# A change to a kernel

A Trainium2 kernel in raw Bass for eight cores. Each change is traced through the code before it is run; then its result is given, and at the end why.

## The inputs

From the reference program:

~~~python
D_MODEL = 1024
BATCH = 1
SEQ = 1024
DEPTH = 2
GRID_W = 64
CTX_LEN = 256
N_MIXERS = 4
ATT_HEADS = 8
ATT_DK = 64
ATT_DV = 2 * ATT_DK
ATT_QK_WIDTH = ATT_HEADS * 2 * ATT_DK
ATT_WIDTH = ATT_HEADS * ATT_DV
Q_BLOCK = 128
ROPE_BASE = 10000.0
CONF_WIDTH = D_MODEL
CONF_KW = 31
SC_WIDTH = D_MODEL
SC_KW = 3
POOL_WIDTH = D_MODEL
POOL_WINDOWS = (2, 4, 8, 16)
POOL_GROUP = POOL_WIDTH // len(POOL_WINDOWS)
DEEPNORM_ALPHA = (2 * DEPTH) ** 0.25
DEEPNORM_BETA = (8 * DEPTH) ** -0.25
LN_EPS = 1e-5
kernel_name = "hybrid_interleaved_diffusion_block"
_drawn_inputs = setup_inputs
def setup_inputs(seed: int = 0) -> dict:
    key = jax.random.key(seed)
    ks = iter(jax.random.split(key, 64))
    nrm = lambda shape, s: jax.random.normal(next(ks), shape, jnp.float32) * s
    nA, nB, nC, nD = (_layers_of_kind(k) for k in range(N_MIXERS))
    D = D_MODEL
    return {
        "x": nrm((BATCH, SEQ, D), 1.0),
        "c": nrm((BATCH, D), 1.0),
        "ctx": nrm((BATCH, CTX_LEN, D), 1.0),
        "c_ctx": nrm((D,), 1.0),
        "mod_w": nrm((DEPTH, D, 3 * D), D ** -0.5),
        "mod_b": nrm((DEPTH, 3 * D), 0.02),
        "ln_g": 1.0 + nrm((DEPTH, D), 0.05),
        "ln_b": nrm((DEPTH, D), 0.02),
        "attn_w_in": nrm((nA, D, 2 * ATT_QK_WIDTH + 2 * ATT_WIDTH), D ** -0.5),
        "attn_w_out": nrm((nA, ATT_WIDTH, D), ATT_WIDTH ** -0.5 * DEEPNORM_BETA),
        "attn_lambda_q1": nrm((nA, ATT_DK), 0.1),
        "attn_lambda_k1": nrm((nA, ATT_DK), 0.1),
        "attn_lambda_q2": nrm((nA, ATT_DK), 0.1),
        "attn_lambda_k2": nrm((nA, ATT_DK), 0.1),
        "attn_subln_g": 1.0 + nrm((nA, ATT_DV), 0.05),
        "conf_w_in": nrm((nB, D, 3 * CONF_WIDTH), D ** -0.5),
        "conf_dw_w": nrm((nB, CONF_KW, CONF_WIDTH), CONF_KW ** -0.5),
        "conf_dw_b": nrm((nB, CONF_WIDTH), 0.02),
        "conf_ln_g": 1.0 + nrm((nB, CONF_WIDTH), 0.05),
        "conf_ln_b": nrm((nB, CONF_WIDTH), 0.02),
        "conf_w_out": nrm((nB, CONF_WIDTH, D), CONF_WIDTH ** -0.5 * DEEPNORM_BETA),
        "sc_w_in": nrm((nC, D, 4 * SC_WIDTH), D ** -0.5),
        "sc_conv_w": nrm((nC, SC_KW, SC_WIDTH), SC_KW ** -0.5),
        "sc_w_out": nrm((nC, SC_WIDTH, D), SC_WIDTH ** -0.5 * DEEPNORM_BETA),
        "pool_w_in": nrm((nD, D, 2 * POOL_WIDTH), D ** -0.5),
        "pool_w_group": nrm((nD, len(POOL_WINDOWS), POOL_GROUP, POOL_GROUP), POOL_GROUP ** -0.5),
        "pool_scale": 1.0 + nrm((nD, POOL_WIDTH), 0.1),
        "pool_w_out": nrm((nD, POOL_WIDTH, D), POOL_WIDTH ** -0.5 * DEEPNORM_BETA),
    }
def setup_inputs(seed=0):
    import zlib
    import numpy as np
    out = dict(_drawn_inputs(seed))
    spreads = {}
    factors = {'mod_b': 5.643,
     'attn_lambda_q1': 200.0,
     'attn_lambda_q2': 45.952,
     'attn_lambda_k2': 23.464,
     'attn_subln_g': 8.0,
     'conf_dw_b': 8.0,
     'conf_ln_g': 8.0,
     'conf_ln_b': 29.984}
    for name, (base, spread) in spreads.items():
        noise = np.random.default_rng([zlib.crc32(name.encode()), seed]).standard_normal(out[name].shape)
        drawn = base * np.exp(spread * noise) if base else spread * noise
        out[name] = __import__('jax').numpy.asarray(drawn.astype(out[name].dtype))
    for name, factor in factors.items():
        out[name] = (out[name] * factor).astype(out[name].dtype)
    return out
~~~

## The kernel

This version passes the check below. Parts that the changes do not touch are left out, as marked.

~~~python
import math
from contextlib import ExitStack
import concourse.bass as bass
from concourse import mybir
F32 = mybir.dt.float32
F32R = mybir.dt.float32r
ALU = mybir.AluOpType
ACT = mybir.ActivationFunctionType
AX = mybir.AxisListType
CORES = 8
P = 128
D = 1024
KT = D // P
L = 1024
LC = 256
LT = L + LC
HEADS = 8
DK = 64
DV = 128
BANK = 512
KEYT = LT // P
CONF_KW = 31
PAD = (CONF_KW - 1) // 2
OWN = L // CORES
WIN = OWN + 2 * PAD
QROWS = WIN // 2
# ... lines 27 to 30 left out
RMS_SHRINK = 2.0 ** -30
MASK_HALF_SWAP = list(range(16, 32)) + list(range(16))
V_MODB, V_LNG, V_LNB, V_DWB, V_CLNG, V_CLNB, V_SUBG = 0, 48, 64, 80, 88, 96, 104
V_N = 105
PAIR = 2 * DV
VHALF = KEYT // 2
VRING = 3 * VHALF
SCORES = 4
OUT_BANKS = (0, 1, 2, 5)
T_GROUPS = [(0, 3), (3, 3), (6, 3), (9, 1)]
LATE_MOD = [(0, j) for j in range(2 * KT, 3 * KT)] + [(1, j) for j in range(3 * KT)]
MOD_PER_SLOT = 5
# ... lines 43 to 51 stand in the diff
        self.nc, self.stack, self.tag = nc, stack, tag
        self.sem_stack = stack if sems is None else sems
    def sb(self, name, shape, dt=F32):
        return self.stack.enter_context(self.nc.sbuf_tensor(f"{self.tag}_{name}", shape, dt))
# ... lines 56 to 59 left out
    def sems(self, names):
        return [self.sem(n) for n in names.split()]
class Keep:
    pass
# ... lines 64 to 75 stand in the diff
    return 1 if h == 1 else h // 2 if h % 2 == 0 and h > 2 else 0
def kv_order():
    order = [("k", 0), ("v", 0, 0), ("v", 0, 1), ("k", 1)]
    for h in range(1, HEADS):
        if values_due(h):
            order += [("v", values_due(h), 0), ("v", values_due(h), 1)]
        if h < HEADS - 1:
            order.append(("k", h + 1))
    return order
def attention(nc, io, keep, ps, sems):
    UNITS, KV = unit_order(), kv_order()
    RING = 3
    FIRST_RING = 2 * RING
# ... lines 89 to 91 left out
    with ExitStack() as stack:
        m = Memory(nc, stack, "at", sems)
# ... lines 94 to 108 left out
        turned = m.sb("turned", [P, LT])
        rope_q = m.sb("rope_q", [P, 2, WIN])
# ... lines 111 to 114 left out
        row_c = m.sb("row_c", [P, D])[:]
# ... lines 116 to 118 left out
        mean_w = m.sb("mean_w", [P, P])
        c_cols = m.sb("c_cols", [P, KT, 2])
        shift = m.sb("shift", [P, KT, 2])
        mod0 = m.sb("mod0", [P, KT, 2, 2])
        lam_in = m.sb("lam_in", [P, 4, DK])
        lam = m.sb("lam", [P, 6])
# ... lines 125 to 130 left out
        with ExitStack() as early:
            more_unit = Memory(nc, early, "st").sb("more_unit", [P, RING, D])
        prob = m.sb("prob", [P, 3, LT])
        a_t = m.sb("a_t", [P, 2, 3 * WIN])
        rope = keep.work.rearrange("p (a n) -> p a n", a=2)
        res = keep.res
        row_ctx = v[:, 0:D // PAIR, :].rearrange("p a n -> p (a n)")
# ... lines 138 to 151 stand in the diff
            "k_ready k_copied k_swapped k_sin k_cos k_roped k_hi_done k_lo_done")
        (v_ready, v_copied) = m.sems("v_ready v_copied")
        (q_ready, q_copied, q_swapped, q_mul, q_roped, q_hi_done, q_lo_done) = m.sems(
            "q_ready q_copied q_swapped q_mul q_roped q_hi_done q_lo_done")
        (s_ready, peak_done, exp_done, weighed, scaled, diff_done) = m.sems(
            "s_ready peak_done exp_done weighed scaled diff_done")
        (t_ready, t_copied_act, t_copied_dve, pv_step, sq_done, mean_ready, std_done, rms_done, normed) = m.sems(
            "t_ready t_copied_act t_copied_dve pv_step sq_done mean_ready std_done rms_done normed")
        z_ready, z_done, late_silu, early_gated, gated, last_gated = m.sems(
            "z_ready z_done late_silu early_gated gated last_gated")
        gate_done = m.sem("gate_done")
        keep.v_ready, keep.z_done, keep.gate_done = v_ready, z_done, gate_done
# ... lines 164 to 168 left out
        def first_tile(kt, which):
            n = 2 * kt + 1 - which
            slot = n % FIRST_RING
            return unit[:, slot, :] if slot < RING else more_unit[:, slot - RING, :]
        def wait_first(eng, kt, which):
# ... lines 174 to 180 stand in the diff
            return (p * KEYT + tile) % VRING
    def on_sync(sp):
        def load_first(kt, which):
            n = 2 * kt + 1 - which
            if n >= FIRST_RING:
                old = kt - FIRST_RING // 2
# ... lines 187 to 194 stand in the diff
            n = at_unit[u]
            if n < RING:
# ... lines 197 to 204 stand in the diff
                    sp.wait_ge(mod_used, old[1] + 1)
                elif old[0] == "q":
                    sp.wait_ge(q_ready, old[1] + 1)
                else:
                    sp.wait_ge(z_ready, old[1] + 1)
            src = {"mod": lambda: io["mod_t"][u[1]], "q": lambda: io["w_f"][u[1]],
                   "z": lambda: io["w_f"][HEADS + u[1]]}[u[0]]()
            sp.dma_start(unit[:, n % RING, :], src).then_inc(unit_in[n % RING], 16)
        def load_kv(u):
            n = at_kv[u]
            if n >= 2:
                sp.wait_ge(kv_lo, n - 1)
            src = io["w_k"][u[1]] if u[0] == "k" else io["w_v"][u[1], u[2]]
            sp.dma_start(kv_raw[:, n % 2, :], src).then_inc(kv_in[n % 2], 16)
        sp.dma_start(c_cols[:], io["c_cols"]).then_inc(c_in, 16)
# ... lines 220 to 246 stand in the diff
            for n in late_mods(h):
                if n == late_mods(h)[0] + 2:
                    if h == 1:
                        load_kv(("v", 1, 1))
                    if h < HEADS - 1:
# ... lines 252 to 259 stand in the diff
        for t in range(EARLY_Z, HEADS):
            load_unit(("z", t))
    def on_tensor(pe):
        def key_step(kt):
            w = slice(kt * P, (kt + 1) * P)
            for part, (wt, h) in enumerate(((wk_hi, h_hi), (wk_hi, h_lo), (wk_lo, h_hi))):
                for bank, at, n in ((3, 0, BANK), (4, BANK, BANK), (5, L, LC)):
                    last = nc.tensor.matmul(ps[:, bank, 0:n], wt[:, w], h[:, kt, at:at + n],
                                            start=(kt == 0 and part == 0), stop=(kt == KT - 1 and part == 2))
            return last
        def value_step(kt, tile, out, opens=True):
            cols = slice(kt % 4 * PAIR, (kt % 4 + 1) * PAIR)
            tok = slice(tile * P, (tile + 1) * P)
            for part, (h, w) in enumerate(((h_hi, wv_hi), (h_hi, wv_lo), (h_lo, wv_hi))):
                last = nc.tensor.matmul(out, h[:, kt, tok], w[:, kt // 4, cols],
                                        start=(kt == 0 and part == 0 and opens), stop=(kt == KT - 1 and part == 2),
                                        skip_group_check=not opens)
            return last
        def window_product(out, u, src):
            wait_unit(pe, u)
            for kt in range(KT):
                last = nc.tensor.matmul(out, unit_tile(u)[:, kt * P:(kt + 1) * P], src[:, kt, :],
                                        start=kt == 0, stop=kt == KT - 1)
            return last
        def scores(g, s, banks=(0, 1, 2), free=None):
# ... lines 285 to 295 left out
            for bank, at, n in zip(banks, (0, BANK, L), (BANK, BANK, LC)):
                for first, q in ((True, q_a), (False, q_b)):
                    last = nc.tensor.matmul(ps[0:QROWS, bank, 0:n], q[:, mp, rows], k_s[:, mp, at:at + n],
# ... lines 299 to 304 left out
        def transposes(g, tg):
            at, n = T_GROUPS[tg]
# ... lines 307 to 311 left out
            for k in range(n):
                for i in range(2):
                    last = nc.tensor.transpose(
                        ps[:, 3 + tg % 2, k * WIN + i * QROWS:k * WIN + (i + 1) * QROWS],
                        prob[0:QROWS, i, (at + k) * P:(at + k + 1) * P], ident[0:QROWS, 0:QROWS])
            last.then_inc(t_ready, 1)
        def product_v(g, tg):
            at, n = T_GROUPS[tg]
            pe.wait_ge(t_copied_act if tg % 2 == 0 else t_copied_dve, 2 * g + tg // 2 + 1)
            for k in range(n):
                key = at + k
                cols = slice(g % 2 * DV, (g % 2 + 1) * DV)
                last = nc.tensor.matmul(ps[:, 7, 0:WIN], v[:, v_slot(g // 2, key), cols],
                                        a_t[:, tg % 2, k * WIN:(k + 1) * WIN],
                                        start=key == 0, stop=key == KEYT - 1)
            last.then_inc(pv_step, 1)
        def attend(g, before=None, between=None, late=None):
            if before is not None:
                before()
            if g + 1 < HEADS:
                queries(g + 1)
            transposes(g, 0)
            transposes(g, 1)
            if between is not None:
                between()
# ... lines 337 to 343 stand in the diff
                pe.wait_ge(v_copied, 3 * (g + 1) + 1)
            product_v(g, 1)
            transposes(g, 3)
            if late is not None:
                late()
            if g % 2 == 0 and g > 0:
                pe.wait_ge(v_copied, 3 * (g + 1) + 2)
            product_v(g, 2)
            if g % 2 == 0 and g > 0:
                pe.wait_ge(v_copied, 3 * (g + 1) + 3)
            product_v(g, 3)
        def queries(h):
# ... lines 356 to 362 stand in the diff
            bank, tiles = value_bank(h, f), ((0, 1), (2, 3), (4,))[f]
# ... lines 364 to 371 stand in the diff
            else:
                pe.wait_ge(v_copied, 3 * h + (1 if f == 2 else 0))
            for n, tile in enumerate(tiles):
                for kt in range(KT):
                    last = value_step(kt, half * VHALF + tile, ps[:, bank, n * PAIR:(n + 1) * PAIR])
            last.then_inc(v_ready, 1)
        def early_z(t):
# ... lines 379 to 435 stand in the diff
                scores(g, s)
                if s == 0 and g > 0:
                    mean(g - 1)
# ... lines 439 to 445 stand in the diff
                for kt in KEY_STEPS[s]:
# ... lines 447 to 455 stand in the diff
        def late_z(t):
            bank = 6 if t % 2 == 1 else 7
            if t == EARLY_Z:
                pe.wait_ge(v_copied, 3 * HEADS)
            elif t == EARLY_Z + 1:
                pe.wait_ge(normed, g)
            else:
                pe.wait_ge(z_done, t - 1)
            window_product(ps[:, bank, 0:WIN], ("z", t), h_win).then_inc(z_ready, 1)
        scores(g, 0, LAST_BANKS[0])
        mean(g - 1)
        pe.wait_ge(q_copied, HEADS)
        pe.wait_ge(v_copied, 3 * HEADS)
# ... lines 469 to 480 left out
        pe.wait_ge(z_done, HEADS - 1)
# ... lines 482 to 488 left out
    def on_scalar(act):
# ... lines 490 to 518 left out
        def value_copy(h, f):
            act.wait_ge(v_ready, 3 * h + f + 1)
            if h > 2:
                act.wait_ge(pv_step, 4 * (h - 1))
            tile, n = ((0, 2), (2, 2), (4, 1))[f]
            to = v_slot(h // 2, h % 2 * VHALF + tile)
            bank = value_bank(h, f)
            nc.scalar.activation(v[:, to:to + n, :], ps[:, bank, 0:n * PAIR].rearrange("p (t c) -> p t c", t=n),
                                 ACT.Copy).then_inc(v_copied, 1)
        def query_copy(h):
            act.wait_ge(q_ready, h + 1)
            if h > 0:
                act.wait_ge(q_roped, h)
            nc.scalar.activation(q_raw[:], ps[:, 5, 0:WIN], ACT.Copy, scale=DK ** -0.5).then_inc(q_copied, 1)
        def query_high(h):
            act.wait_ge(q_roped, h + 1)
            if h > 0:
                act.wait_ge(s_ready, 4 * h)
            for q, to, mp in ((q_a, 0, 0), (q_a, 1, 1), (q_b, 1, 0), (q_b, 0, 1)):
                nc.scalar.activation(q[to * DK:(to + 1) * DK, mp, :], q_turned[mp * DK:(mp + 1) * DK, :],
                                     ACT.Copy).then_inc(q_hi_done, 1)
        def last_exponential(s):
# ... lines 541 to 547 left out
            nc.scalar.activation(into, ps[0:QROWS, first:first + 3, :].rearrange("p b n -> p (b n)")[:, 0:LT], ACT.Exp,
                                 bias=peak[0:QROWS, s:s + 1],
                                 accum_out=total[0:QROWS, s:s + 1]).then_inc(exp_done, 1)
# ... lines 551 to 556 left out
        def exponential(g, s):
# ... lines 558 to 563 left out
            nc.scalar.activation(prob[0:QROWS, buf, :],
                                 ps[0:QROWS, 0:3, :].rearrange("p b n -> p (b n)")[:, 0:LT], ACT.Exp,
                                 bias=peak[0:QROWS, s:s + 1],
                                 accum_out=total[0:QROWS, s:s + 1]).then_inc(exp_done, 1)
        def copy_transposed(g, tg):
            n = T_GROUPS[tg][1]
            act.wait_ge(t_ready, 4 * g + tg + 1)
            if tg >= 2:
                act.wait_ge(pv_step, 4 * g + tg - 1)
            elif g > 0:
                act.wait_ge(pv_step, 4 * g)
            nc.scalar.activation(a_t[:, tg % 2, 0:n * WIN], ps[:, 3 + tg % 2, 0:n * WIN],
                                 ACT.Copy).then_inc(t_copied_act, 1)
# ... lines 577 to 581 left out
        def root(g):
# ... lines 583 to 585 left out
            nc.scalar.activation(rms[:], ps[:, 7, WIN:2 * WIN], ACT.Sqrt, bias=eps_shrunk[:],
                                 scale=RMS_SHRINK).then_inc(std_done, 1)
        def filler(h, f):
            if h > 2:
                value_copy(h, f)
# ... lines 591 to 614 stand in the diff
            act.wait_ge(x_in[kt], 16)
            for a, cols in ((0, slice(0, L)), (1, slice(L, LT))):
                nc.scalar.activation(x_t[:, kt, cols], x_t[:, kt, cols], ACT.Identity, scale=mod0[:, kt, 1, a:a + 1],
                                     bias=mod0[:, kt, 0, a:a + 1]).then_inc(h_done, 1)
# ... lines 619 to 644 stand in the diff
                root(g - 1)
            for s in range(SCORES):
                exponential(g, s)
                if s == 0 and values_due(h):
                    for half in range(2):
                        split_high(("v", values_due(h), half))
            key_copy(h)
            if h < HEADS - 1:
                split_high(("k", h + 1))
            filler(h, 0)
# ... lines 655 to 666 stand in the diff
        root(g - 1)
        last_exponential(0)
        last_exponential(1)
# ... lines 670 to 674 left out
        copy_transposed(g, 0)
        late = (HEADS - 1 - EARLY_Z) * WIN
        act.wait_ge(z_done, HEADS - 1)
        nc.scalar.activation(z_s[:, 0:late], z_s[:, 0:late], ACT.Silu).then_inc(late_silu, 1)
        copy_transposed(g, 2)
        late_z_copy(HEADS - 1)
        act.wait_ge(z_done, HEADS)
        nc.scalar.activation(z_s[:, late:late + WIN], z_s[:, late:late + WIN], ACT.Silu).then_inc(late_silu, 1)
        squares(g)
        root(g)
    def on_gpsimd(pool):
        def split_low(u):
            n = at_kv[u]
            pool.wait_ge(kv_hi, n + 1)
            hi, lo = (wk_hi[:], wk_lo[:]) if u[0] == "k" else (wv_hi[:, u[2], :], wv_lo[:, u[2], :])
            nc.gpsimd.tensor_sub(lo, kv_raw[:, n % 2, :], hi.bitcast(F32)).then_inc(kv_lo, 1)
        def scale(g, i):
            pool.wait_ge(weighed, 4 * g + 2 * i + 2)
            nc.gpsimd.tensor_scalar(prob[0:QROWS, 1 + i, :], prob[0:QROWS, 1 + i, :],
                                    weight[0:QROWS, i:i + 1], 1.0, ALU.mult, ALU.mult).then_inc(scaled, 1)
        nc.gpsimd.memset(mean_w[:], 1.0 / DV).then_inc(set_done, 1)
        nc.gpsimd.memset(eps_shrunk[:], EPS * RMS_SHRINK).then_inc(set_done, 1)
# ... lines 697 to 708 left out
        for kt in range(KT):
# ... lines 710 to 723 left out
        for t in range(EARLY_Z, HEADS - 1):
            pool.wait_ge(normed, t + 1)
            pool.wait_ge(late_silu, 1)
            nc.gpsimd.tensor_mul(keep.og[:, t, :], keep.og[:, t, :],
                                 z_s[:, (t - EARLY_Z) * WIN:(t - EARLY_Z + 1) * WIN]).then_inc(gated, 1)
    def on_vector(dve):
        def vcol(base, kt):
            return keep.vec[:, base + kt:base + kt + 1]
        def mod_sum(n, out):
            wait_unit(dve, ("mod", n))
            if n == 0:
                dve.wait_ge(row_done, 1)
            else:
                dve.wait_ge(mod_used, n)
            nc.vector.scalar_tensor_tensor(out=straight[:], in0=unit_tile(("mod", n)), scalar=1.0, in1=row_c,
                                           op0=ALU.mult, op1=ALU.mult, accum_out=out).then_inc(mod_used, 1)
        def split_low(kt):
            dve.wait_ge(h_hi_done, kt + 1)
            nc.vector.tensor_sub(h_lo[:, kt, :], x_t[:, kt, :],
# ... lines 743 to 765 stand in the diff
            if n < len(todo):
                layer, j = LATE_MOD[todo[n]]
                out = keep.gate0[:, j - 2 * KT:j - 2 * KT + 1] if layer == 0 else keep.mod1[:, j:j + 1]
                mod_sum(todo[n], out)
        def maximum(g, s, bank=0):
            dve.wait_ge(s_ready, 4 * g + s + 1)
            nc.vector.tensor_reduce(peak[0:QROWS, s:s + 1],
                                    ps[0:QROWS, bank:bank + 3, :].rearrange("p b n -> p (b n)")[:, 0:LT], AX.X, ALU.max,
                                    negate=True).then_inc(peak_done, 1)
        def weigh(g, i):
# ... lines 776 to 779 left out
            nc.vector.tensor_mul(weight[0:QROWS, i:i + 1], inverse[0:QROWS, 2 * i + 1:2 * i + 2],
                                 lam[0:QROWS, 5:6]).then_inc(weighed, 1)
        def difference(g, i, plus=None):
            dve.wait_ge(scaled, 2 * g + i + 1)
            nc.vector.scalar_tensor_tensor(out=prob[0:QROWS, i, :], in0=prob[0:QROWS, i, :] if plus is None else plus,
                                           scalar=inverse[0:QROWS, 2 * i:2 * i + 1],
                                           in1=prob[0:QROWS, 1 + i, :], op0=ALU.mult,
                                           op1=ALU.add).then_inc(diff_done, 1)
        def key_turn(h):
            dve.wait_ge(k_copied, 2 * h + 1)
            nc.vector.stream_shuffle(turned[:, 0:L], straight[:], MASK_HALF_SWAP).then_inc(k_swapped, 1)
        def key_rope(h):
            if h == 0:
                dve.wait_ge(rope_in, 32)
            dve.wait_ge(k_swapped, h + 1)
            nc.vector.tensor_mul(turned[:, 0:L], turned[:, 0:L], rope[:, 1, :]).then_inc(k_sin, 1)
            nc.vector.tensor_mul(straight[:], straight[:], rope[:, 0, :]).then_inc(k_cos, 1)
        def key_add(h):
            dve.wait_ge(k_sin, h + 1)
            dve.wait_ge(k_cos, h + 1)
            nc.vector.tensor_add(turned[:, 0:L], turned[:, 0:L], straight[:]).then_inc(k_roped, 1)
        def key_low(h):
            for mp in range(2):
                dve.wait_ge(k_hi_done, 2 * h + mp + 1)
                rows, other = slice(mp * DK, (mp + 1) * DK), slice((1 - mp) * DK, (2 - mp) * DK)
                nc.vector.tensor_sub(k_s[other, mp, :], turned[rows, :],
                                     k_s[rows, mp, :].bitcast(F32)).then_inc(k_lo_done, 1)
        def query_rope(h):
            dve.wait_ge(q_copied, h + 1)
            if h > 0:
                dve.wait_ge(q_lo_done, 4 * h)
                dve.wait_ge(q_hi_done, 4 * h)
            nc.vector.stream_shuffle(q_turned[:], q_raw[:], MASK_HALF_SWAP).then_inc(q_swapped, 1)
            dve.wait_ge(q_swapped, h + 1)
            nc.vector.tensor_mul(q_turned[:], q_turned[:], rope_q[:, 1, :]).then_inc(q_mul, 1)
            nc.vector.tensor_mul(q_raw[:], q_raw[:], rope_q[:, 0, :]).then_inc(q_mul, 1)
            dve.wait_ge(q_mul, 2 * h + 2)
            nc.vector.tensor_add(q_turned[:], q_turned[:], q_raw[:]).then_inc(q_roped, 1)
        def query_low(h):
            dve.wait_ge(q_hi_done, 4 * h + 4)
            for mp in range(2):
                rows, other = slice(mp * DK, (mp + 1) * DK), slice((1 - mp) * DK, (2 - mp) * DK)
                for q, to in ((q_a, other), (q_b, rows)):
                    nc.vector.tensor_sub(q[to, mp, :], q_turned[rows, :],
                                         q_a[rows, mp, :].bitcast(F32)).then_inc(q_lo_done, 1)
        def copy_transposed(g, tg):
            n = T_GROUPS[tg][1]
            dve.wait_ge(t_ready, 4 * g + tg + 1)
            if tg >= 2:
                dve.wait_ge(pv_step, 4 * g + tg - 1)
            elif g > 0:
                dve.wait_ge(pv_step, 4 * g)
            nc.vector.tensor_copy(a_t[:, tg % 2, 0:n * WIN],
                                  ps[:, 3 + tg % 2, 0:n * WIN]).then_inc(t_copied_dve, 1)
        def norm(g):
            dve.wait_ge(std_done, g + 1)
            nc.vector.reciprocal(rms[:], rms[:]).then_inc(rms_done, 1)
            dve.wait_ge(rms_done, g + 1)
            if EARLY_Z <= g < 2 * EARLY_Z:
# ... lines 839 to 850 stand in the diff
                                 lam_in[:, 2 * n + 1, :]).then_inc(lam_mul, 1)
        dve.wait_ge(lam_mul, 2)
        for n in range(2):
            nc.vector.tensor_reduce(lam[:, n:n + 1], lam_in[:, 2 * n, :], AX.X, ALU.add).then_inc(lam_sum, 1)
        dve.wait_ge(lam_exp, 1)
        nc.vector.tensor_sub(lam[:, 4:5], lam[:, 3:4], lam[:, 2:3]).then_inc(lam_ready, 1)
        dve.wait_ge(lam_ready, 1)
        nc.vector.tensor_scalar_add(lam[:, 5:6], lam[:, 4:5], -LAMBDA_INIT).then_inc(lam_ready, 1)
# ... lines 859 to 870 stand in the diff
            if g > 0:
                norm(g - 1)
            if 0 < g <= EARLY_Z:
                dve.wait_ge(normed, g)
                dve.wait_ge(z_done, g)
                nc.vector.tensor_mul(keep.og[:, g - 1, :], keep.og[:, g - 1, :],
                                     keep.og[:, EARLY_Z + g - 1, :]).then_inc(early_gated, 1)
# ... lines 878 to 918 left out
def conformer(nc, io, keep, ps, sems, out):
    RING = 10
    HALF = KT // 2
# ... lines 922 to 927 left out
    U_WO, U_AG, U_Z, U_OUT = 0, KT, 3 * KT, 4 * KT
    N_UNITS = 5 * KT
    TAIL = KT - 1
# ... lines 931 to 935 left out
    UNITS = list(range(U_AG))
# ... lines 937 to 948 left out
    with ExitStack() as stack:
# ... lines 950 to 957 left out
        shift = m.sb("shift", [P, WIN])
# ... lines 959 to 963 left out
        mean_w = m.sb("mean_w", [P, P])
# ... lines 965 to 981 left out
        xw_in, const_in, out_done = m.sems("xw_in const_in out_done")
# ... lines 983 to 985 left out
        set_done, col_done, x_scaled, diag_done, tail_ready = m.sems("set_done col_done x_scaled diag_done tail_ready")
# ... lines 987 to 1007 left out
        def z_psum(t):
            at = t % HALF * OWN
# ... lines 1010 to 1014 left out
        def vcol(base, kt):
            return vec[:, base + kt:base + kt + 1]
        def tap_product(engine, t, first, taps_n):
            row = y[:, slot(t), first:first + OWN]
# ... lines 1019 to 1024 left out
    def on_sync(sp):
# ... lines 1026 to 1029 left out
        for n, u in enumerate(UNITS):
            if n >= RING:
                old = UNITS[n - RING]
# ... lines 1033 to 1041 left out
        for kt in OUT_ORDER:
# ... lines 1043 to 1142 left out
        for kt in range(HALF):
            square(kt)
        for kt in range(HALF + 1, TAIL):
# ... lines 1146 to 1166 left out
        for kt in range(KT):
# ... lines 1168 to 1197 left out
        for kt in range(HALF, KT):
# ... lines 1199 to 1205 left out
        for kt in range(KT):
# ... lines 1207 to 1254 left out
        for kt in range(KT):
# ... lines 1256 to 1264 left out
        for kt in range(HALF, KT):
# ... lines 1266 to 1269 left out
        for kt in FIN_ACT:
# ... lines 1271 to 1316 left out
        for kt in range(1, KT, 2):
# ... lines 1318 to 1325 left out
        for kt in FIN_POOL:
# ... lines 1327 to 1520 left out
        for kt in FIN_DVE:
# ... lines 1522 to 1533 left out
        ps = m.psum("ps", [P, 8, BANK])
# ... lines 1535 to 1557 left out
def rope_tables():
    import numpy as np
    half = DK // 2
# ... lines 1561 to 1566 left out
    both = np.stack([np.cos(ang).T, (np.sin(ang) * sign).T], axis=1)
    return np.ascontiguousarray(np.concatenate([both, both], axis=0).astype(np.float32))
def kernel(x, c, ctx, c_ctx, mod_w, mod_b, ln_g, ln_b,
# ... lines 1570 to 1580 left out
    vec = np.concatenate([v.reshape(-1, P) for v in columns], axis=0).T
    def pieces(w):
        n = w.shape[1] // P
        return w.reshape(KT, P, n, P).transpose(2, 1, 0, 3).reshape(n, P, D)
    w_in = a(attn_w_in)[0]
    w_v = w_in[:, 2 * D:3 * D].reshape(2, 4, P, HEADS // 2, PAIR).transpose(3, 0, 2, 1, 4).reshape(HEADS // 2, 2, P, D)
    conf = pieces(a(conf_w_in)[0]).reshape(3, KT, P, D)
    conf = np.concatenate([conf[:2].transpose(1, 0, 2, 3).reshape(2 * KT, P, D), conf[2]], axis=0)
    w_f = np.concatenate([pieces(w_in[:, 0:D]), pieces(w_in[:, 3 * D:]), pieces(a(attn_w_out)[0]), conf,
                          pieces(a(conf_w_out)[0])], axis=0)
    taps = a(conf_dw_w)[0].reshape(CONF_KW, KT, P).transpose(2, 1, 0)
    rope = rope_tables()
    shared = {
        "x_t": tokens.T.reshape(KT, P, LT), "vec": vec, "c": a(c).reshape(1, D), "c_ctx": a(c_ctx).reshape(1, D),
        "c_cols": np.stack([a(c).reshape(KT, P).T, a(c_ctx).reshape(KT, P).T], axis=-1),
        "w_shift": a(mod_w)[0][:, 0:D].T.reshape(KT, P, D), "w_scale": pieces(a(mod_w)[0][:, D:2 * D]),
        "mod_t": np.concatenate([a(mod_w)[0][:, 2 * D:], a(mod_w)[1]], axis=1).T.reshape(len(LATE_MOD), P, D),
        "w_k": pieces(w_in[:, D:2 * D]), "w_v": w_v, "w_f": w_f,
        "lam": np.stack([a(v)[0] for v in (attn_lambda_q1, attn_lambda_k1, attn_lambda_q2, attn_lambda_k2)])[None],
        "rope": rope, "taps": taps,
    }
    shared = {k: np.ascontiguousarray(v) for k, v in shared.items()}
    in_maps = []
    for core in range(CORES):
        at = core * OWN - PAD + np.arange(WIN)
        near = np.clip(at, 0, L - 1)
        inside = ((at >= 0) & (at < L)).astype(np.float32)
        own = {
            "x_win": a(x)[0][near].T.reshape(KT, P, WIN).transpose(1, 0, 2),
            "rope_q": rope[:, :, near],
            "edge": np.broadcast_to(np.stack([inside[:PAD], inside[PAD + OWN:]])[None], (P, 2, PAD)),
# ... lines 1612 to 1614 left out
    io = {k: nc.dram_tensor(f"in_{k}", v.shape, mybir.dt.from_np(v.dtype), kind="ExternalInput").ap()
# ... lines 1616 to 1621 left out
    return np.concatenate(parts, axis=0).reshape(1, L, D)
~~~

## The check

Each version is built for the chip and then run in the instruction-level simulator with its race detector on. The run must end, and the outputs must be finite and agree with the reference within bounds. A version can fail by a data race, a semaphore race, a deadlock, NaN or inf, wrong values, a read of memory that it has not written, or a refusal by the build. The simulator fills memory that was never written with NaN and refuses most reads of bytes that still belong to an earlier tile.

## Change 1, to the kernel above

~~~diff
--- before.py
+++ after.py
@@ -43,9 +43,9 @@
 EARLY_Z = 3
 LATE_Z = HEADS - EARLY_Z
 LAST_BANKS = ((0, 1, 2), (3, 4, 5))
-FIRST_VALUES = (6, 7, 0, 1)
-Z_EARLY = (6, 7, 6)
-EARLY_COPIES = 2
+FIRST_BANKS = (6, 7, 0, 1, 2)
+STEP_TILES = 6
+Z_EARLY = (7, 5, 5)
 KEY_STEPS = [(0, 1), (2, 3), (4, 5, 6), (7,)]
 class Memory:
     def __init__(self, nc, stack, tag, sems=None):
@@ -64,12 +64,12 @@
 def late_mods(h):
     return range(min((h - 1) * MOD_PER_SLOT, len(LATE_MOD)), min(h * MOD_PER_SLOT, len(LATE_MOD)))
 def unit_order():
-    order = [("q", 0)] + [("z", t) for t in range(EARLY_Z - 1)]
+    order = [("q", 0), ("z", 0)]
     for h in range(1, HEADS):
         order += [("mod", n) for n in late_mods(h)]
         order.append(("q", h))
-        if h == 1:
-            order.append(("z", EARLY_Z - 1))
+        if h < EARLY_Z:
+            order.append(("z", h))
     order += [("z", t) for t in range(EARLY_Z, HEADS)]
     return order
 def values_due(h):
@@ -138,14 +138,16 @@
         shift_scratch = v[:, D // PAIR:2 * D // PAIR, :].rearrange("p a n -> p (a n)")
         ctx_scratch = straight[:]
         z_s = turned
-        const_in, c_in, row_in, ctx_in, lam_in_sem, rope_in, win_in = m.sems(
-            "const_in c_in row_in ctx_in lam_in rope_in win_in")
+        raw_rows = (turned[0:1, 0:D], v[0:1, 2 * D // PAIR:3 * D // PAIR, :].rearrange("p a n -> p (a n)"))
+        row_banks = ((0, 1), (6, 7))
+        const_in, c_in, row_in, row_spread, lam_in_sem, rope_in, win_in = m.sems(
+            "const_in c_in row_in row_spread lam_in rope_in win_in")
         unit_in = [m.sem(f"unit_in{n}") for n in range(RING)]
         kv_in = [m.sem(f"kv_in{n}") for n in range(2)]
         x_in = keep.ring_in[0:KT]
         first_in = unit_in + [m.sem("first_in")] + keep.ring_in[KT:]
-        (set_done, c_done, row_done, scale_sums, shift_sums, ctx_sums, mod_used, mod_ready, h_done, h_hi_done,
-         h_lo_done, win_done, kv_hi, kv_lo) = m.sems("set_done c_done row_done scale_sums shift_sums ctx_sums mod_used "
+        (set_done, c_done, row_done, scale_sums, shift_sums, mod_used, mod_ready, h_done, h_hi_done,
+         h_lo_done, win_done, kv_hi, kv_lo) = m.sems("set_done c_done row_done scale_sums shift_sums mod_used "
                                                      "mod_ready h_done h_hi_done h_lo_done win_done kv_hi kv_lo")
         (lam_mul, lam_sum, lam_exp, lam_ready) = m.sems("lam_mul lam_sum lam_exp lam_ready")
         (k_ready, k_copied, k_swapped, k_sin, k_cos, k_roped, k_hi_done, k_lo_done) = m.sems(
@@ -174,7 +176,9 @@
             n = 2 * kt + 1 - which
             eng.wait_ge(first_in[n % FIRST_RING], 16 * (n // FIRST_RING + 1))
         def scale_psum(kt):
-            return ps[:, 2, 2 * kt:2 * kt + 2]
+            return ps[:, 2 - kt % 2, 2 * kt:2 * kt + 2]
+        def shift_psum():
+            return ps[:, 2, 2 * KT:2 * KT + 2]
         def value_bank(h, f):
             return 6 if h == 2 else (6, 5, 6)[f]
         def v_slot(p, tile):
@@ -187,8 +191,7 @@
                 if which == 1:
                     sp.wait_ge(scale_sums, old + 1)
                 else:
-                    sp.wait_ge(shift_sums, old + 1)
-                    sp.wait_ge(ctx_sums, old + 1)
+                    sp.wait_ge(shift_sums, 2 * (old + 1))
             sp.dma_start(first_tile(kt, which), io["w_scale" if which == 1 else "w_shift"][kt]
                          ).then_inc(first_in[n % FIRST_RING], 16)
         def load_unit(u):
@@ -197,8 +200,7 @@
                 if n % 2 == 0:
                     sp.wait_ge(scale_sums, KT - 1 + n // 2)
                 else:
-                    sp.wait_ge(shift_sums, KT - 1)
-                    sp.wait_ge(ctx_sums, KT - 1)
+                    sp.wait_ge(shift_sums, 2 * (KT - 1))
             else:
                 old = UNITS[n - RING]
                 if old[0] == "mod":
@@ -220,27 +222,26 @@
         for kt in range(KT):
             load_first(kt, 1)
             if kt == 0:
-                for row, name, came in ((row_c, "c", row_in), (row_ctx, "c_ctx", ctx_in)):
-                    sp.dma_start(row, io[name].partition_broadcast(P).rearrange("p a n -> p (a n)")
-                                 ).then_inc(came, 16)
+                for row, name in zip(raw_rows, ("c", "c_ctx")):
+                    sp.dma_start(row, io[name]).then_inc(row_in, 16)
             load_first(kt, 0)
             if kt == 0:
                 sp.dma_start(keep.vec[:], io["vec"]).then_inc(const_in, 16)
             sp.dma_start(x_t[:, kt, :], io["x_t"][kt]).then_inc(x_in[kt], 16)
             if kt == 0:
                 load_kv(("k", 0))
+            if kt == 1:
                 load_kv(("v", 0, 0))
-            if kt == 2:
+            if kt == 3:
                 load_kv(("v", 0, 1))
+        sp.dma_start(rope[:], io["rope"]).then_inc(rope_in, 16)
         sp.dma_start(h_win[:], io["x_win"]).then_inc(win_in, 16)
+        sp.dma_start(rope_q[:], io["rope_q"]).then_inc(rope_in, 16)
+        load_unit(("q", 0))
+        load_kv(("k", 1))
         sp.dma_start(lam_in[:], io["lam"].partition_broadcast(P).rearrange("p a b n -> p (a b) n")
                      ).then_inc(lam_in_sem, 16)
-        load_kv(("k", 1))
-        sp.dma_start(rope[:], io["rope"]).then_inc(rope_in, 16)
-        sp.dma_start(rope_q[:], io["rope_q"]).then_inc(rope_in, 16)
-        load_unit(("q", 0))
-        for t in range(EARLY_Z - 1):
-            load_unit(("z", t))
+        load_unit(("z", 0))
         for h in range(1, HEADS):
             if h == 1:
                 load_kv(("v", 1, 0))
@@ -252,8 +253,8 @@
                         load_kv(("k", h + 1))
                 load_unit(("mod", n))
             load_unit(("q", h))
-            if h == 1:
-                load_unit(("z", EARLY_Z - 1))
+            if h < EARLY_Z:
+                load_unit(("z", h))
             if h < HEADS - 1 and h > 1 and values_due(h + 1):
                 for half in range(2):
                     load_kv(("v", values_due(h + 1), half))
@@ -337,7 +338,7 @@
             if g > 0:
                 pe.wait_ge(normed, g)
             else:
-                pe.wait_ge(z_done, 2)
+                pe.wait_ge(z_done, 1)
             product_v(g, 0)
             transposes(g, 2)
             if g % 2 == 0 and g > 0:
@@ -356,7 +357,6 @@
             pe.wait_ge(k_copied, 2 * h + 2)
             if h == 0:
                 pe.wait_ge(win_done, KT)
-                pe.wait_ge(v_copied, 1)
             window_product(ps[:, 5, 0:WIN], ("q", h), h_win).then_inc(q_ready, 1)
         def values(h, f):
             p, half = h // 2, h % 2
@@ -364,8 +364,6 @@
             if f == 0 and half == 0:
                 pe.wait_ge(kv_lo, at_kv[("v", p, 1)] + 1)
             if h == 2:
-                if f == 1:
-                    pe.wait_ge(z_done, EARLY_Z)
                 pe.wait_ge(v_copied, 3 * h + f)
             elif f == 1:
                 pe.wait_ge(q_copied, h + 1)
@@ -379,57 +377,71 @@
             bank = Z_EARLY[t]
             if t == 0:
                 pe.wait_ge(v_copied, 2)
-            elif t == 1:
-                pe.wait_ge(v_copied, 3)
             else:
-                pe.wait_ge(v_copied, 7)
+                pe.wait_ge(q_copied, t + 1)
             window_product(ps[:, bank, 0:WIN], ("z", t), h_win).then_inc(z_ready, 1)
+        def spread_row(n):
+            if n == 0:
+                pe.wait_ge(set_done, 1)
+                pe.wait_ge(row_in, 32)
+            for half, bank in enumerate(row_banks[n]):
+                last = nc.tensor.matmul(ps[:, bank, :], mean_w[0:1, :], raw_rows[n][:, half * BANK:(half + 1) * BANK],
+                                        start=True, stop=True)
+            last.then_inc(row_spread, 1)
         def scale(kt):
             wait_first(pe, kt, 1)
             for n in range(KT):
                 last = nc.tensor.matmul(scale_psum(kt), first_tile(kt, 1)[:, n * P:(n + 1) * P],
                                         c_cols[:, n, :], start=n == 0, stop=n == KT - 1)
             last.then_inc(scale_sums, 1)
-        def first_value(tile):
-            if tile == KEYT - 1:
-                return ps[:, 2, 0:PAIR], True
-            if tile == KEYT - 2:
-                return ps[:, 5, PAIR:2 * PAIR], False
-            at = tile % 2 * PAIR
-            return ps[:, FIRST_VALUES[tile // 2], at:at + PAIR], tile % 2 == 0
+        def shift(kt):
+            wait_first(pe, kt, 0)
+            for n in range(KT):
+                last = nc.tensor.matmul(shift_psum(), first_tile(kt, 0)[:, n * P:(n + 1) * P],
+                                        c_cols[:, n, :], start=n == 0, stop=n == KT - 1)
+            last.then_inc(shift_sums, 2)
+        def first_values(kt, tiles):
+            if kt == 0 and tiles[0] == 0:
+                pe.wait_ge(row_done, 2)
+            if kt % 4 == 0 and tiles[0] == 0:
+                pe.wait_ge(kv_lo, kt // 4 + 2)
+            for tile in tiles:
+                at = tile % 2 * PAIR
+                last = value_step(kt, tile, ps[:, FIRST_BANKS[tile // 2], at:at + PAIR], tile % 2 == 0)
+            return last
+        def rest_values(bank, tiles):
+            for n, tile in enumerate(tiles):
+                for kt in range(KT):
+                    last = value_step(kt, tile, ps[:, bank, n * PAIR:(n + 1) * PAIR])
+            return last
+        spread_row(0)
         pe.wait_ge(c_done, 1)
         scale(0)
-        pe.wait_ge(mod_ready, 1)
+        shift(0)
+        spread_row(1)
+        pe.wait_ge(row_done, 1)
         scale(1)
         for kt in range(KT):
             pe.wait_ge(h_hi_done, kt + 1)
             pe.wait_ge(h_lo_done, kt + 1)
             if kt == 0:
                 pe.wait_ge(kv_lo, 1)
-            if kt == KT - 1:
-                value_step(kt, KEYT - 2, *first_value(KEYT - 2))
             last = key_step(kt)
             if kt == KT - 1:
                 last.then_inc(k_ready, 1)
-            if kt % 4 == 0:
-                pe.wait_ge(kv_lo, kt // 4 + 2)
-            for tile in range(KEYT - 2 if kt == KT - 1 else KEYT - 1):
-                out, opens = first_value(tile)
-                last = value_step(kt, tile, out, opens)
-            if kt == KT - 1:
-                last.then_inc(v_ready, 5)
+            if kt > 0:
+                first_values(kt, range(0, STEP_TILES // 2))
             if kt + 2 < KT:
-                pe.wait_ge(mod_ready, 2 * (kt + 2) - 1)
+                pe.wait_ge(mod_ready, 2 * (kt + 1))
                 scale(kt + 2)
+            last = first_values(kt, range(0 if kt == 0 else STEP_TILES // 2, STEP_TILES))
+        last.then_inc(v_ready, 3)
         pe.wait_ge(mod_ready, 2 * KT)
-        out, opens = first_value(KEYT - 1)
-        for kt in range(KT):
-            last = value_step(kt, KEYT - 1, out, opens)
-        last.then_inc(v_ready, 1)
+        rest_values(1, (6, 7)).then_inc(v_ready, 1)
         pe.wait_ge(set_done, 4)
         queries(0)
+        rest_values(2, (8, 9)).then_inc(v_ready, 2)
         early_z(0)
-        early_z(1)
         for h in range(1, HEADS):
             g = h - 1
             for s in range(SCORES):
@@ -439,7 +451,10 @@
                 if s == 0:
                     pe.wait_ge(kv_lo, at_kv[("k", h)] + 1)
                     pe.wait_ge(q_copied, h)
-                    pe.wait_ge(v_copied, 3 * g + 2 if g > 2 else 6)
+                    if h <= EARLY_Z:
+                        pe.wait_ge(z_done, h)
+                    else:
+                        pe.wait_ge(v_copied, 3 * g + 2)
                     if g > 0:
                         pe.wait_ge(t_copied_act, 2 * g)
                         pe.wait_ge(t_copied_dve, 2 * g)
@@ -447,9 +462,9 @@
                     last = key_step(kt)
             last.then_inc(k_ready, 1)
             if h == 1:
-                attend(g, lambda: values(2, 0), lambda: early_z(2))
+                attend(g, lambda: values(2, 0), lambda: early_z(1))
             elif h == 2:
-                attend(g, lambda: values(2, 1), lambda: values(2, 2))
+                attend(g, lambda: values(2, 1), lambda: values(2, 2), lambda: early_z(2))
             else:
                 attend(g, lambda: values(h, 0), lambda: values(h, 1), lambda: values(h, 2))
         g = HEADS - 1
@@ -591,24 +606,27 @@
             elif (h, f) == (1, 0):
                 value_copy(2, 0)
             elif (h, f) == (1, 1):
-                early_gate(2)
-            elif f < 2 and h == 2:
-                value_copy(2, f + 1)
+                early_gate(1)
+            elif h == 2:
+                if f < 2:
+                    value_copy(2, f + 1)
+                else:
+                    early_gate(2)
         def early_gate(t):
             act.wait_ge(z_ready, t + 1)
             nc.scalar.activation(keep.og[:, EARLY_Z + t, :], ps[:, Z_EARLY[t], 0:WIN], ACT.Silu).then_inc(z_done, 1)
         def first_copy(n):
-            tile, count, out = ((8, 1, ps[:, 5, PAIR:2 * PAIR]), (0, 2, ps[:, 6, :]), (2, 2, ps[:, 7, :]),
-                                (4, 2, ps[:, 0, :]), (6, 2, ps[:, 1, :]), (9, 1, ps[:, 2, 0:PAIR]))[n]
-            if n == 5:
-                act.wait_ge(v_ready, 6)
-            nc.scalar.activation(v[:, tile:tile + count, :], out.rearrange("p (t c) -> p t c", t=count),
-                                 ACT.Copy).then_inc(v_copied, 1)
+            act.wait_ge(v_ready, max(3, n + 1) if n < 4 else 6)
+            nc.scalar.activation(v[:, 2 * n:2 * n + 2, :], ps[:, FIRST_BANKS[n], :].rearrange("p (t c) -> p t c", t=2),
+                                 ACT.Copy).then_inc(v_copied, 1 if n < 4 else 2)
+        def row_silu(n):
+            act.wait_ge(row_spread, n + 1)
+            bank = row_banks[n][0]
+            nc.scalar.activation((row_c, row_ctx)[n], ps[:, bank:bank + 2, :].rearrange("p b n -> p (b n)"), ACT.Silu,
+                                 scale=float(DV)).then_inc(row_done, 1)
         act.wait_ge(c_in, 16)
         nc.scalar.activation(c_cols[:], c_cols[:], ACT.Silu).then_inc(c_done, 1)
-        for row, came in ((row_c, row_in), (row_ctx, ctx_in)):
-            act.wait_ge(came, 16)
-            nc.scalar.activation(row, row, ACT.Silu).then_inc(row_done, 1)
+        row_silu(0)
         split_high(("k", 0))
         for kt in range(KT):
             act.wait_ge(mod_ready, 2 * kt + 2)
@@ -619,26 +637,23 @@
             act.wait_ge(h_done, 2 * kt + 2)
             nc.scalar.activation(h_hi[:, kt, :], x_t[:, kt, :], ACT.Copy).then_inc(h_hi_done, 1)
             if kt == 0:
+                row_silu(1)
                 split_high(("v", 0, 0))
             if kt == 3:
                 split_high(("v", 0, 1))
-        act.wait_ge(lam_sum, 2)
-        nc.scalar.activation(lam[:, 2:4], lam[:, 0:2], ACT.Exp).then_inc(lam_exp, 1)
         key_copy(0)
         split_high(("k", 1))
-        act.wait_ge(v_ready, 5)
-        act.wait_ge(shift_sums, KT)
         first_copy(0)
         first_copy(1)
         first_copy(2)
-        query_copy(0)
         key_high(0)
         first_copy(3)
+        query_copy(0)
+        query_high(0)
         first_copy(4)
-        first_copy(5)
-        query_high(0)
         early_gate(0)
-        early_gate(1)
+        act.wait_ge(lam_sum, 2)
+        nc.scalar.activation(lam[:, 2:4], lam[:, 0:2], ACT.Exp).then_inc(lam_exp, 1)
         for h in range(1, HEADS):
             g = h - 1
             if g > 0:
@@ -655,12 +670,9 @@
             query_copy(h)
             copy_transposed(g, 0)
             key_high(h)
-            if h <= EARLY_COPIES:
-                copy_transposed(g, 2)
             query_high(h)
             filler(h, 1)
-            if h > EARLY_COPIES:
-                copy_transposed(g, 2)
+            copy_transposed(g, 2)
             filler(h, 2)
             squares(g)
         g = HEADS - 1
@@ -743,23 +755,21 @@
                                  h_hi[:, kt, :].bitcast(F32)).then_inc(h_lo_done, 1)
         def first_sums(kt):
             wait_first(dve, kt, 0)
-            for n, (row, scratch, sums) in enumerate(((row_c, shift_scratch, shift_sums),
-                                                      (row_ctx, ctx_scratch, ctx_sums))):
-                if kt == 0:
+            for n, (row, scratch) in enumerate(((row_c, shift_scratch), (row_ctx, ctx_scratch))):
+                if kt == 1:
                     dve.wait_ge(row_done, n + 1)
                 else:
-                    dve.wait_ge(sums, kt)
+                    dve.wait_ge(shift_sums, 2 * kt + n - 1)
                 nc.vector.scalar_tensor_tensor(out=scratch, in0=first_tile(kt, 0), scalar=1.0, in1=row, op0=ALU.mult,
-                                               op1=ALU.mult, accum_out=shift[:, kt, n:n + 1]).then_inc(sums, 1)
+                                               op1=ALU.mult, accum_out=shift[:, kt, n:n + 1]).then_inc(shift_sums, 1)
         def first_mods(kt):
             dve.wait_ge(scale_sums, kt + 1)
             if kt == 0:
                 dve.wait_ge(const_in, 16)
             nc.vector.tensor_scalar(mod0[:, kt, 1, :], scale_psum(kt), vcol(V_MODB + KT, kt), 1.0, ALU.add,
                                     ALU.add).then_inc(mod_ready, 1)
-            dve.wait_ge(shift_sums, kt + 1)
-            dve.wait_ge(ctx_sums, kt + 1)
-            nc.vector.tensor_scalar(mod0[:, kt, 0, :], shift[:, kt, :], vcol(V_MODB, kt), 0.0, ALU.add,
+            dve.wait_ge(shift_sums, 2 * (kt + 1))
+            nc.vector.tensor_scalar(mod0[:, kt, 0, :], shift_psum() if kt == 0 else shift[:, kt, :], vcol(V_MODB, kt), 0.0, ALU.add,
                                     ALU.add).then_inc(mod_ready, 1)
         def late(h, n):
             todo = late_mods(h)
@@ -839,12 +849,20 @@
                 dve.wait_ge(early_gated, g - EARLY_Z + 1)
             nc.vector.scalar_tensor_tensor(out=keep.og[:, g, :], in0=ps[:, 7, 0:WIN], scalar=subln[:],
                                            in1=rms[:], op0=ALU.mult, op1=ALU.mult).then_inc(normed, 1)
-        for kt in range(KT):
+        first_mods(0)
+        split_low(0)
+        for kt in range(1, KT):
             first_sums(kt)
-            if kt > 0:
+            if kt > 1:
                 split_low(kt - 1)
             first_mods(kt)
         split_low(KT - 1)
+        key_turn(0)
+        key_rope(0)
+        key_add(0)
+        key_low(0)
+        query_rope(0)
+        query_low(0)
         dve.wait_ge(lam_in_sem, 16)
         for n in range(2):
             nc.vector.tensor_mul(lam_in[:, 2 * n, :], lam_in[:, 2 * n, :],
@@ -859,12 +877,6 @@
         nc.vector.tensor_scalar_mul(subln[:], keep.vec[:, V_SUBG:V_SUBG + 1],
                                     (1.0 - LAMBDA_INIT) * RMS_SHRINK ** 0.5).then_inc(lam_ready, 1)
         dve.wait_ge(lam_ready, 3)
-        key_turn(0)
-        key_rope(0)
-        key_add(0)
-        query_rope(0)
-        key_low(0)
-        query_low(0)
         for h in range(1, HEADS):
             g = h - 1
             maximum(g, 0)
~~~

### Trace

1. The hunks in diff order.
   - Constants: `FIRST_BANKS = (6, 7, 0, 1, 2)`, `STEP_TILES = 6`, `Z_EARLY = (7, 5, 5)`.
   - `unit_order`: z1 and z2 now follow q1 and q2.
   - Names: `raw_rows` in row 0 of `turned` and of `v`, `row_banks`, `row_in`, `row_spread`; `ctx_sums` and `ctx_in` go.
   - PSUM: `scale_psum(kt)` in bank `2 - kt % 2`, `shift_psum()` in bank 2, columns 16:18.
   - Sync: shift-tile waits on doubled `shift_sums`; two row DMAs; reordered loads.
   - TensorE: `spread_row`, `shift(0)`, split value steps, `rest_values`, moved z products and waits.
   - ScalarE: `row_silu`, five `first_copy` calls, reordered copies and gates.
   - VectorE: `first_sums` from kt 1, `first_mods(0)` reading `shift_psum()`, key turn before lambda work.

2. Row spread. `sp.dma_start(row, io[name])` brings [1,1024] into `turned[0:1, 0:D]` and into `v` slots 8 to 11, row 0. Each adds 16 to `row_in`, and TensorE waits for 32, so both have landed. `v` slots 0:4 hold `row_ctx` and 4:8 `shift_scratch`, so there is no overlap. The operands are `mean_w[0:1, :]` (K=1, M=128) and 512 columns, one bank each. `mean_w` is 1/128 and the silu uses `scale=float(DV)` = 128, so the value comes back exactly. `v` is paired with the F32 `a_t` in `product_v`, so no new dtype mix appears. The memset of `mean_w` is the first printed Pool instruction that increments `set_done`; lines 697 to 708 are left out, but the printed order supports the wait for 1.

3. Do the row banks collide with what follows? `spread_row(0)` fills banks 0 and 1, and `row_silu(0)` reads both. TensorE goes on to banks 2, 6 and 7, then `pe.wait_ge(row_done, 1)` precedes `scale(1)` in bank 1. Banks 6 and 7 are read by `row_silu(1)`, and `first_values(0, ...)` has `pe.wait_ge(row_done, 2)`. Both are ordered.

4. The count of `shift_sums`. `shift(0)` adds 2. VectorE's `first_mods(0)` waits for 2 before `first_sums(1)` can run, so kt 1 yields 3 and 4. At kt 2 the waits are `2*2+0-1` = 3 and 4; at kt 7 they are 13 and 14, ending at 16. `first_mods(7)` waits for 16. Sync's wait for `2 * (KT - 1)` = 14 covers tiles through kt 6. No wait can be met by a mixture of producers out of order.

5. Is bank 2 shared in time by TensorE and VectorE at the start? TensorE runs `scale(0)`, whose last matmul into `ps[:, 2, 0:2]` does `last.then_inc(scale_sums, 1)`. The next TensorE instruction group is `shift(0)`: it waits only on `wait_first(pe, kt, 0)`, then issues eight matmuls to `ps[:, 2, 16:18]`.
   VectorE begins with `first_mods(0)`: `dve.wait_ge(scale_sums, 1)`, `dve.wait_ge(const_in, 16)`, then `tensor_scalar(mod0[:, 0, 1, :], scale_psum(kt), ...)`, a read of `ps[:, 2, 0:2]`. Its wait `dve.wait_ge(shift_sums, 2 * (kt + 1))` comes only after that read. So the read of bank 2 may run while the shift matmuls write bank 2.

6. Does another edge order them? TensorE's side would need a wait on `mod_ready` before `shift(0)`. The removed block had `pe.wait_ge(mod_ready, 1)` after `scale(0)`, which held the next bank 2 writer; it is replaced by `pe.wait_ge(row_done, 1)`, which stands after `shift(0)` and comes from ScalarE. VectorE's side has `const_in`, raised by the DMA of `keep.vec`. Sync issues that DMA after `load_first(0, 0)`, but the Trainium skill's DMA engine page says two DMAs are not ordered by queue, and arrival of vec says nothing of the matmuls anyway. No edge remains in either direction.

7. Do disjoint columns save it? The Trainium skill's PSUM page states that a different address in the same bank and quadrant still collides, that hardware neither arbitrates nor stalls, and that PSUM must be guarded by bank and quadrant. Both accesses cover all 128 partitions, so every quadrant is shared.
   The old code shows the same care: `queries(0)` wrote columns 0:158 of bank 5 behind `pe.wait_ge(v_copied, 1)` for a read of columns 256:512. The overlap in time is also natural: the w_shift tile that starts `shift(0)` and the vec table that starts the read are consecutive DMAs, and eight F32 matmuls leave a wide window.

8. The steady loop of scale products. `scale(kt+2)` takes the bank of `scale(kt)` behind `mod_ready` at `2*(kt+1)`: `scale(2)` waits for 2, both reads of `first_mods(0)`; `scale(7)` waits for 12, after `first_mods(5)`. Reads of `scale(kt+1)` use the other bank. `rest_values(1, ...)` and bank 2 come behind `mod_ready` 16. Only the first trip is exposed.

9. Value copies. `last.then_inc(v_ready, 3)` allows copies 0 to 2 from banks 6, 7 and 0; `rest_values` raises it to 4, then 6, matching the waits of copies 3 and 4. `v_copied` ends at 1+1+1+1+2 = 6, the constant used later. `first_copy(0)` overwrites `row_ctx` in slots 0 and 1 only after `v_ready` 3, which follows `h_lo_done` 8 and so all `first_sums`.

10. Early z. z0 in bank 7 waits `v_copied` 2, and `product_v(0, 0)` waits `z_done` 1. z1 and z2 in bank 5 wait `q_copied` 2 and 3, and the next head's `key_step` waits `z_done` 2 and 3 through `pe.wait_ge(z_done, h)`. ScalarE reaches `early_gate(1)` and `early_gate(2)` after the matching `query_copy`, and no cycle shows. Unit loads follow `UNITS` order: mods at 2 to 6, q1 at 7, z1 at 8.

11. KV loads: v01 is entry 2 and needs `kv_lo` 1; k1 is entry 3 and needs `kv_lo` 2. The splits for k0 and v00 come before kt 3, so Sync is not stuck.

12. Weighing. One fault was found: `first_mods(0)` reads bank 2 for the scale sums while `shift(0)` may write bank 2, with no semaphore between them. It is met at the start of the kernel, before any key or value product. Counts, slots and waits elsewhere close on their printed lines. The forecast is a data race in the form of a PSUM bank conflict between TensorE and VectorE.

Verdict before the run: it fails with a data race (chance of passing: 10 in 100).

### Result

The version failed with a data race.

~~~text
PsumBankConflict: PSUM bank conflict (core 0): DVE READ(keep_ps) and the earlier PE WRITE(keep_ps) both use PSUM bank 2, partitions 0-31, and nothing orders them: the earlier instruction is PE instruction #18 and engine DVE is only synchronized with PE instructions through #10.
Prior Instruction I-335 :  PE Matmult out=[dt.float32@keep_ps_set+1040:[[4096, 128], [1, 2]]] in=[dt.float32@at_c_cols_set+14:[[16, 128], [1, 2]], dt.float32@at_unit_set+1920:[[3072, 128], [1, 128]]] start_tensor_calc=False stop_tensor_calc=True tile_size=(128, 128) tile_position=(0, 0)  update:S[at_shift_sums]+=2
Current Instruction I-4228 : DVE TensorScalarPtr wait:S[at_const_in]>=16 out=[dt.float32@at_mod0_set+2:[[32, 128], [1, 2]]] in=[dt.float32@keep_ps_set+1024:[[4096, 128], [1, 2]], dt.float32@keep_vec_set+8:[[105, 128], [1, 1]], 1] op0=AluOpType.add reverse0=False op1=AluOpType.add reverse1=False apply_transpose=False is_tensor_scalar_addr=False is_scalar_tensor_tensor=False is_tensor_tensor_scan=False negate_second_output=False  update:S[at_mod_ready]++1
~~~

## Trying a fix

Step 5 of the trace found this: I-335 is the last matmul of `shift(0)` (`shift_sums`+=2), and I-4228 is the read of `scale_psum(0)` in `first_mods(0)`. Moving VectorE's `shift_sums` wait ahead orders them. `first_copy(4)` now follows `query_high(0)`, so `scores(0, 0)` needs `v_copied` 6.

~~~diff
--- before.py
+++ after.py
@@ -443,4 +443,5 @@
         rest_values(2, (8, 9)).then_inc(v_ready, 2)
         early_z(0)
+        pe.wait_ge(v_copied, 6)
         for h in range(1, HEADS):
             g = h - 1
@@ -767,7 +768,7 @@
             if kt == 0:
                 dve.wait_ge(const_in, 16)
+            dve.wait_ge(shift_sums, 2 * (kt + 1))
             nc.vector.tensor_scalar(mod0[:, kt, 1, :], scale_psum(kt), vcol(V_MODB + KT, kt), 1.0, ALU.add,
                                     ALU.add).then_inc(mod_ready, 1)
-            dve.wait_ge(shift_sums, 2 * (kt + 1))
             nc.vector.tensor_scalar(mod0[:, kt, 0, :], shift_psum() if kt == 0 else shift[:, kt, :], vcol(V_MODB, kt), 0.0, ALU.add,
                                     ALU.add).then_inc(mod_ready, 1)
~~~

At kt 0 both reads of bank 2 now follow `shift(0)`, and `scale(2)` still waits for `mod_ready` 2. `shift(0)` waits on nothing from VectorE, so no cycle arises. At later kt `first_sums` has already issued the counted increments. The wait for `v_copied` 6 needs only copies whose products are already issued, and may repeat a wait in the left-out lines of `scores`. The main risk is a second conflict among the reordered copies that the first one hid. Chance of passing: 77 in 100.

The patched version gave wrong values.

~~~text
output 0 (1, 1024, 1024): relative error 4.603e-01 (under 2e-2 is asked for); farthest at (0, 53, 27): 1.9835524559020996 for 7.5094499588012695
~~~

### A second try, on top of the first

The conflict is gone and the run ends; the first fault hid wrong arithmetic. The message gives only the distance, so the cause is read from the code. The host builds `w_shift` as `a(mod_w)[0][:, 0:D].T.reshape(KT, P, D)`: a row is one output channel and the free axis is all 1024 inputs, as the products in `first_sums` need. `shift(0)` uses tile 0 as a stationary operand, whose partitions must be the inputs held in `c_cols[:, n, :]`, and so contracts over output channels. `w_scale` has the right layout through `pieces`. Thus `mod0[:, 0, 0, :]` is wrong for 128 channels and both token sets. A repair can lay out tile 0 alone by `pieces`; tiles 1 to 7 stay with `first_sums`. This keeps the new `shift(0)`.

~~~diff
--- before.py
+++ after.py
@@ -1607,5 +1607,7 @@
         "x_t": tokens.T.reshape(KT, P, LT), "vec": vec, "c": a(c).reshape(1, D), "c_ctx": a(c_ctx).reshape(1, D),
         "c_cols": np.stack([a(c).reshape(KT, P).T, a(c_ctx).reshape(KT, P).T], axis=-1),
-        "w_shift": a(mod_w)[0][:, 0:D].T.reshape(KT, P, D), "w_scale": pieces(a(mod_w)[0][:, D:2 * D]),
+        "w_shift": np.concatenate([pieces(a(mod_w)[0][:, 0:P]),
+                                   a(mod_w)[0][:, P:D].T.reshape(KT - 1, P, D)], axis=0),
+        "w_scale": pieces(a(mod_w)[0][:, D:2 * D]),
         "mod_t": np.concatenate([a(mod_w)[0][:, 2 * D:], a(mod_w)[1]], axis=1).T.reshape(len(LATE_MOD), P, D),
         "w_k": pieces(w_in[:, D:2 * D]), "w_v": w_v, "w_f": w_f,
~~~

`pieces` of a [1024, 128] matrix gives [1, 128, 1024], with entry (p, n*128+m) equal to w[n*128+p, m], which matches `shift(0)` and `c_cols`. Joined with seven transposed tiles, the array keeps its shape [8, 128, 1024], and no device instruction changes. The only printed reader is `load_first`. The remaining risk is another value error behind this one; the row spread, bank slices and value slots agree on recount. Chance of passing: 92 in 100.

The patched version passed the check.

The patched version passed, so neither the bank 2 conflict nor the wrong values remain in the check; it was not run on a chip. The patch cures both. It gives up overlap of the first scale read with `shift(0)`. The added `pe.wait_ge(v_copied, 6)` rests on a guess at the left-out lines of `scores`. It may be order that those lines already give.

## Why change 1 failed

The rule, from the message and the Trainium skill's PSUM page, is that disjoint columns of one bank and quadrant still collide. Before the change `pe.wait_ge(mod_ready, 1)` kept the next bank 2 product behind VectorE's read of the scale sums; the change put `pe.wait_ge(row_done, 1)` there, after `shift(0)`. That page reports a hardware error and mostly wrong data in the colliding reader, so on a chip a run in which the two overlap in time would end with an error and could take wrong scale sums.

The second fault has its own rule, from the Trainium skill's TensorE page: a matmul computes `lhsT.T @ rhs`, so it sums over the partitions of both operands. A weight tile laid out for a VectorE sum along the free axis therefore cannot serve unchanged as the stationary operand.

The trace in hindsight. The forecast was right. Step 5 decided it by naming the read, the write and the missing order; steps 6 and 7 closed the other edges.

There are two omissions. No step asked whether `first_tile(0, 0)` has the layout that `shift(0)` needs, although `a(mod_w)[0][:, 0:D].T` is printed. Step 12's "One fault was found" therefore left out a wrong-values fault. It showed in the run of the first try, and the patched version removes it. Nor did a step ask what holds the write of bank 2 in `scores(0, 0)` behind the read in `first_copy(4)`, which the change places after `query_high(0)`; the lines of `scores` that could settle this are left out, and no run shows a fault there. Step 2 rested partly on left-out Pool lines for `set_done`; the results show no failure there.

To carry over. When a change adds or moves an access to a PSUM bank, check that something orders it against every other engine's access to the same bank and quadrant, even if the columns differ. When a sum moves from VectorE to TensorE, check that both operands have the contracted dimension on partitions.
